# A change to a kernel

A Trainium2 kernel in Tile. Each change is traced through the code before it is run; then its result is given, and at the end why.

## The inputs

From the reference program:

~~~python
D_MODEL = 2048
BATCH = 1
SEQ = 256
DEPTH = 2
DEC_BATCH = 8
DEC_SEQ = 8
PAST_LEN = 256
PAGE_SIZE = 128
HEAD_DIM = 128
EPS = 1e-6
NEG_INF = -1e30
Q_BLOCK = 128
CONV_WIDTH = 31
CONV_BUF = CONV_WIDTH - 1
D_CONV = D_MODEL // 2
POOL_WINDOWS = (2, 4, 8, 16)
N_POOL_GROUPS = len(POOL_WINDOWS)
D_POOL = D_MODEL // 2
POOL_GROUP = D_POOL // N_POOL_GROUPS
POOL_BUF = max(POOL_WINDOWS) - 1
AB_IN = 2 * D_CONV + D_POOL
AB_OUT = D_CONV + D_POOL
NSA_HEADS = (D_MODEL // 2) // HEAD_DIM
NSA_KV_HEADS = 2
NSA_GROUP = NSA_HEADS // NSA_KV_HEADS
NSA_BLOCK = 64
NSA_TOPN = 16
NSA_WINDOW = 512
NSA_BRANCHES = 3
NSA_KV_W = 2 * NSA_KV_HEADS * HEAD_DIM
DSA_HEADS = (D_MODEL // 2) // HEAD_DIM
DSA_KV_HEADS = 2
DSA_GROUP = DSA_HEADS // DSA_KV_HEADS
DSA_KV_W = 2 * DSA_KV_HEADS * HEAD_DIM
IDX_HEADS = 8
IDX_DIM = 64
DSA_TOPK_MAX = 256
CD_IN = sum(CD_SPLITS)
CD_OUT = (NSA_HEADS + DSA_HEADS) * HEAD_DIM
N_ATTN_HEADS = NSA_HEADS + DSA_HEADS
N_BUCKETS = 32
~~~

The reference program's inputs, by name, type and shape:

~~~text
x_prompt: float32 [1, 256, 2048]
x_sample: float32 [8, 8, 2048]
state_conv: float32 [1, 8, 30, 1024]
state_pool: float32 [1, 8, 15, 1024]
cache_nsa_cmp: float32 [1, 20, 128, 2, 2, 128]
cache_nsa_sel: float32 [1, 20, 128, 2, 2, 128]
cache_nsa_win: float32 [1, 8, 256, 2, 2, 128]
cache_dsa_kv: float32 [1, 20, 128, 2, 2, 128]
cache_dsa_idx: float32 [1, 20, 128, 64]
page_table: int32 [8, 2]
norm_mix: float32 [2, 2048]
norm_ffn: float32 [2, 2048]
norm_final: float32 [2048]
ab_w_in: float32 [1, 2048, 3072]
ab_conv_w: float32 [1, 31, 1024]
ab_conv_b: float32 [1, 1024]
ab_ln_g: float32 [1, 1024]
ab_ln_b: float32 [1, 1024]
ab_pool_w: float32 [1, 4, 256, 256]
ab_pool_scale: float32 [1, 1024]
ab_w_out: float32 [1, 2048, 2048]
cd_w_in: float32 [1, 2048, 4704]
cd_w_cmp: float32 [1, 2, 64, 2]
cd_w_out: float32 [1, 2048, 2048]
rel_bias: float32 [32, 16]
ffn_w1: float32 [2, 2048, 8192]
ffn_w2: float32 [2, 8192, 2048]
~~~

## The kernel

This version passes the check below. Parts that the changes do not touch are left out, as marked.

~~~python
import math
from collections import deque
from contextlib import ExitStack
import numpy as np
import concourse.bass as bass
import concourse.tile as tile
from concourse import mybir
from concourse._compat import with_exitstack
F32 = mybir.dt.float32
F32R = mybir.dt.float32r
I32 = mybir.dt.int32
AF = mybir.ActivationFunctionType
ALU = mybir.AluOpType
PSUM = bass.MemoryType.PSUM
D = 2048
NP = 256
NS = 64
N = NP + NS
KT = 16
EPS = 1e-6
CONV_W = 31
WINDOWS = (2, 4, 8, 16)
BIG = 1e30
WR = 4
LATER = 3000
TW = 391
# ... lines 27 to 72 left out
def tile_hybrid_step(ctx: ExitStack, tc: tile.TileContext, a, stop=None):
    nc = tc.nc
    enter = ctx.enter_context
    cp = enter(tc.tile_pool(name="cp", bufs=1))
    wp = enter(tc.tile_pool(name="wp", bufs=3))
    ev = enter(tc.tile_pool(name="ev", bufs=2))
    psmm = enter(tc.tile_pool(name="psmm", bufs=2, space=PSUM))
    ps_t = enter(tc.tile_pool(name="ps_t", bufs=2, space=PSUM))
    Ah = cp.tile([128, KT, N], F32R, name="Ah")
    Al = cp.tile([128, KT, N], F32R, name="Al")
    Bdh = cp.tile([128, 8, N], F32R, name="Bdh")
    Bdl = cp.tile([128, 8, N], F32R, name="Bdl")
    ident = cp.tile([128, 128], F32, name="ident")
    ones_d = cp.tile([128, 1], F32, name="ones_d")
    nc.gpsimd.memset(ones_d, 1.0 / D)
    ones_c = cp.tile([128, 128], F32, name="ones_c")
    nc.gpsimd.memset(ones_c, 1.0 / 1024)
    vec = cp.tile([128, 112], F32, name="vec")
    V_MIX, V_FFN, V_FIN, V_CB, V_LG, V_LB, V_PS = 0, 32, 64, 80, 88, 96, 104
    l0 = ExitStack()
    l0p = l0.enter_context(tc.tile_pool(name="l0", bufs=1))
    xT = l0p.tile([128, KT, N], F32, name="xT")
    Bnh = l0p.tile([128, 8, N], F32R, name="Bnh")
    Bnl = l0p.tile([128, 8, N], F32R, name="Bnl")
    def split8(lo, hi):
        return lambda k: lo[:, k] if k < 8 else hi[:, k - 8]
    Ahk, Alk = (lambda k: Ah[:, k]), (lambda k: Al[:, k])
    Bh, Bl = split8(Bnh, Bdh), split8(Bnl, Bdl)
    dr = enter(tc.tile_pool(name="dr", bufs=1, space=bass.MemoryType.DRAM))
    uid = [0]
    def nm(s):
        uid[0] += 1
        return f"{s}_{uid[0]}"
# ... lines 106 to 108 left out
    for o, i, n in (
        (a["conv_s"][0, :, 0:22], a["state_conv"][0, :, 8:30], 4),
        (a["pool_s"][0, :, 0:7], a["state_pool"][0, :, 8:15], 8),
        (a["nsa_win_s"][0, :, 0:248], a["cache_nsa_win"][0, :, 8:256], 1),
    ):
        copies.extend((o[b : b + n], i[b : b + n]) for b in range(0, 8, n))
    def drain(ns):
        while bg and ns > 0:
            c, f = bg.popleft()
            f()
            ns -= c
    def drain_all():
        while bg:
            bg.popleft()[1]()
    def mm_run(calls):
        for i, (args, kw) in enumerate(calls):
            ins = nc.tensor.matmul(*args, **kw)
            if i:
                tc.keep_in_program_order(ins)
    def unit(*args, first=False, **kw):
        unit_(*args, **kw)
        if first:
            with tc.high_priority(offset=-LATER):
                drain_all()
    def unit_(segs, ncol, k0, nk, Xh, Xl, evac, lo="v", budget=0):
        ps = psmm.tile([128, N], F32, tag="mm", name=nm("mm"))
        for ch in range(nk // 8):
            kk = k0 + ch * 8
            raw = wp.tile([128, 8, 128], F32, tag="wr", bufs=WR, name=nm("wr"))
# ... lines 138 to 145 left out
            for q in range(2):
                q4 = slice(q * 4, q * 4 + 4)
                wh = wp.tile([128, 4, 128], F32R, tag="wh", bufs=4, name=nm("wh"))
                nc.scalar.copy(wh[:, :, :ncol], raw[:, q4, :ncol])
                wl = wp.tile([128, 4, 128], F32R, tag="wl", bufs=4, name=nm("wl"))
                eng = nc.vector if lo == "v" else nc.gpsimd
                eng.tensor_sub(wl[:, :, :ncol], raw[:, q4, :ncol], wh[:, :, :ncol].bitcast(F32))
                xo = ch * 8 + q * 4 + (k0 if nk == 8 else 0)
# ... lines 154 to 166 left out
    def rstd(v):
        s = ev.tile([128, 3], F32, tag="rc1", name=nm("sd"))
        nc.scalar.activation(s, v, AF.Sqrt)
        y = ev.tile([128, 3], F32, tag="rc2", name=nm("y0"))
        nc.vector.reciprocal(y, s)
        nc.vector.tensor_mul(s, y, y)
        nc.vector.scalar_tensor_tensor(s, s, -0.5, v, ALU.mult, ALU.mult)
        nc.vector.scalar_tensor_tensor(y, s, 1.5, y, ALU.add, ALU.mult)
        return y
    def mean_cols(acc, ones):
        ps = ps_t.tile([128, 512], F32, tag="tr", name=nm("ms"))
        v = ev.tile([128, 3], F32, tag="rc0", name=nm("var"))
        nc.gpsimd.memset(v, 1.0)
        for i, p in ((0, 128), (1, 128), (2, 64)):
            for j, t in enumerate(acc):
                nc.tensor.matmul(
                    ps[:p, i : i + 1], t[:, i * 128 : i * 128 + p], ones[:, 0:1], start=j == 0, stop=j == len(acc) - 1
                )
        nc.vector.tensor_scalar_add(v[:, 0:2], ps[:, 0:2], EPS)
        nc.vector.tensor_scalar_add(v[:64, 2:3], ps[:64, 2:3], EPS)
        return v
    def token_row(y):
        ps = ps_t.tile([128, 512], F32, tag="tr", name=nm("rb"))
        for i, p in ((0, 128), (1, 128), (2, 64)):
            nc.tensor.matmul(
                ps[:, i * 128 : i * 128 + p], y[:p, i : i + 1].to_broadcast([p, 128]), ident[:p, :p], start=True, stop=True
            )
        r = ev.tile([128, N], F32, tag="r", bufs=2, name=nm("r"))
        nc.vector.tensor_copy(r, ps[:, :N])
        return r
    class Norm:
        def __init__(self, gcol):
            self.g = gcol
            self.acc = ev.tile([128, N], F32, tag="acc", bufs=1, name=nm("acc"))
        def add(self, k, src, square=True):
            g = vec[:, self.g + k : self.g + k + 1]
            nc.scalar.activation(Ah[:, k], src, AF.Copy, scale=g)
            nc.vector.scalar_tensor_tensor(Al[:, k], src, g, Ah[:, k].bitcast(F32), ALU.mult, ALU.subtract)
            if not square:
                return
            if k == 0:
                nc.scalar.activation(self.acc, src, AF.Square)
            else:
                sq = ev.tile([128, N], F32, tag="sq", name=nm("sq"))
                nc.scalar.activation(sq, src, AF.Square)
                nc.gpsimd.tensor_add(self.acc, self.acc, sq)
        def rstd(self):
            made = []
            def get():
                if not made:
                    made.append(token_row(rstd(mean_cols([self.acc], ones_d))))
                return made[0]
            return get
    def pair(src, c0, k0, nk, Xh, Xl, evac, lo="v", budget=0, first=False, pool=psmm, tag="mm"):
        ps = [pool.tile([128, N], F32, tag=tag, name=nm("mm")) for _ in range(2)]
        for ch in range(nk // 4):
            kk = (k0 + ch * 4) * 128
            raw = wp.tile([128, 8, 128], F32, tag="wr", bufs=WR, name=nm("wr"))
# ... lines 225 to 228 left out
            for q in range(2):
                q2 = slice(q * 2, q * 2 + 2)
                wh = wp.tile([128, 4, 128], F32R, tag="wh", bufs=4, name=nm("wh"))
                wh = wh.rearrange("p (k u) c -> p k (u c)", u=2)
                nc.scalar.copy(wh, raw[:, q2])
                wl = wp.tile([128, 4, 128], F32R, tag="wl", bufs=4, name=nm("wl"))
                wl = wl.rearrange("p (k u) c -> p k (u c)", u=2)
                (nc.vector if lo == "v" else nc.gpsimd).tensor_sub(wl, raw[:, q2], wh.bitcast(F32))
                w.append((wh, wl))
            for u in range(2):
# ... lines 239 to 258 left out
    def ffn(l, r, xT, Bh, Bl, after):
        w1, w2 = a["ffn_w1"][l], a["ffn_w2"][l]
        with tc.tile_pool(name="ps_f", bufs=4, space=PSUM) as ps_f:
            pf = dict(pool=ps_f, tag="mf")
            for q in range(4):
                for j in range(0, KT, 2):
                    def evac(ps, u, j=j):
                        t = ev.tile([128, N], F32, tag="t", name=nm("t"))
                        nc.vector.scalar_tensor_tensor(t, ps, 0.0, r(), ALU.max, ALU.mult)
                        h = ev.tile([128, N], F32, tag="sq", name=nm("h"))
                        nc.scalar.activation(h, t, AF.Square)
                        nc.scalar.copy(Bh(j + u), h)
                        nc.vector.tensor_sub(Bl(j + u), h, Bh(j + u).bitcast(F32))
# ... lines 272 to 275 left out
                    def evac(ps, u, n=n):
                        nc.vector.tensor_add(xT[:, n + u], xT[:, n + u], ps)
                        if q == 3:
                            after(n + u)
                    pair(w2[q * D : (q + 1) * D], n * 128, 0, KT, Bh, Bl, evac, **pf)
    with ExitStack() as ph:
        px = ph.enter_context(ExitStack())
        pxp = px.enter_context(tc.tile_pool(name="px", bufs=1))
        ps_x = px.enter_context(tc.tile_pool(name="ps_x", bufs=4, space=PSUM))
        nc.scalar.dma_start(ident, a["ident"])
        warm = ev.tile([128, 1], F32, tag="rc0", name="warm")
        nc.scalar.activation(warm, ones_d[:, 0:1], AF.Square)
        rows = pxp.tile([32, 128], F32, name="rows")
        nc.scalar.dma_start(rows, a["norm_mix"].rearrange("l (k p) -> (l k) p", p=128))
        xs = []
        for q in range(4):
            xr = pxp.tile([128, 3, 512], F32, tag="xr", bufs=4, name=f"xr{q}")
# ... lines 293 to 296 left out
        pt = ps_t.tile([128, 512], F32, tag="tr", name="pt_vec")
        nc.tensor.transpose(pt[:, :32], rows, ident[:32, :32])
        nc.vector.tensor_copy(vec[:, :32], pt[:, :32])
        ssq = pxp.tile([128, 3, 4], F32, name="ssq", bufs=1)
        nc.gpsimd.memset(ssq, 0.0)
        norm = Norm(V_MIX)
        for k in range(KT):
            xr = xs[k // 4]
            f = slice((k % 4) * 128, (k % 4) * 128 + 128)
            pt = ps_x.tile([128, N], F32, tag="x", name=f"pt_x{k}")
# ... lines 307 to 311 left out
        for q in range(4):
            for i, p in ((0, 128), (1, 128), (2, 64)):
                junk = pxp.tile([128, 512], F32, tag="junk", bufs=1, name=nm("junk"))
                nc.scalar.activation(junk[:p], xs[q][:p, i], AF.Square, accum_out=ssq[:p, i, q : q + 1])
        made = []
        def r():
            if not made:
                v = ev.tile([128, 3], F32, tag="rc0", name="var_x")
                nc.vector.tensor_reduce(v, ssq, mybir.AxisListType.X, ALU.add)
                nc.vector.tensor_scalar(v, v, 1.0 / D, EPS, ALU.mult, ALU.add)
                made.append(token_row(rstd(v)))
            return made[0]
        px.close()
        ps_c = ph.enter_context(tc.tile_pool(name="ps_c", bufs=2, space=PSUM))
        pa = ph.enter_context(tc.tile_pool(name="pa", bufs=1))
        cw = pa.tile([128, 2, 124], F32, name="cw")
        pfix = pa.tile([128, 4, 16], F32, name="pfix")
        def tap(t, c):
            i = t * 8 + c
            return cw[:, i // 124, i % 124 : i % 124 + 1]
        c_all = pa.tile([128, 8, N], F32, name="c_all")
        csum = pa.tile([128, N], F32, name="csum")
        W = a["ab_w_in"][0]
        hold = {}
        def conv_setup():
            rows = pa.tile([80, 128], F32, name="rows_b")
# ... lines 338 to 346 left out
            pt = ps_t.tile([128, 512], F32, tag="tr", name="pt_vec_b")
            nc.tensor.transpose(pt[:, :80], rows, ident[:80, :80])
            nc.vector.tensor_copy(vec[:, 32:], pt[:, :80])
            cwr = pa.tile([124, 2, 128], F32, name="cwr")
# ... lines 351 to 353 left out
            pt = ps_t.tile([128, 512], F32, tag="tr", name="pt_cw")
# ... lines 355 to 358 left out
        def state_out(pt, n, c, which, t0):
            so = pa.tile([64, 256], F32, tag="so", bufs=2, name=nm("so"))
            nc.scalar.copy(so[:n, 0:128], pt[:n, 0:128])
            nc.scalar.copy(so[:, 128:256], pt[:64, 128:256])
            f = slice(c * 128, c * 128 + 128)
            nc.sync.dma_start(a[which + "_p"][0, 0, :, f], so[:n, 0:128])
            nc.sync.dma_start(a[which + "_s"][0, :, t0 : t0 + 8, f], so[:, 128:256])
        def ev_a(ps, c):
            if c == 0:
                conv_setup()
            t = ev.tile([128, N], F32, tag="t", name=nm("at"))
            nc.vector.tensor_mul(t, ps, r())
            hold["a"] = t
        def ev_g(ps, c):
            g = ev.tile([128, N], F32, tag="sq", name=nm("gt"))
            nc.vector.tensor_mul(g, ps, r())
            nc.scalar.activation(g, g, AF.Sigmoid)
            ep = pa.tile([128, 286], F32, tag="ep", bufs=2, name=nm("ep"))
            ea = pa.tile([128, 40, 38], F32, tag="ea", bufs=4, name=nm("ea"))
            es = ea[:, 32:40]
            nc.gpsimd.memset(ep[:, 0:30], 0.0)
            stc = pa.tile([120, 2, 128], F32, tag="stc", bufs=2, name=nm("stc"))
            for h in range(2):
                src = a["state_conv"][0, h * 4 : h * 4 + 4, :, c * 128 : (c + 1) * 128]
                nc.sync.dma_start(stc[:, h], src.rearrange("b t c -> (b t) c"))
            pt = ps_t.tile([128, 512], F32, tag="tr", name=nm("pt_sc"))
# ... lines 385 to 396 left out
            def outs():
                us = pa.tile([128, NS], F32, tag="us", bufs=2, name=nm("us"))
                nc.scalar.copy(us.rearrange("p (b t) -> p b t", b=8), es[:, :, 30:38])
                pt = ps_t.tile([128, 512], F32, tag="tr", name=nm("pt_u"))
                nc.tensor.transpose(pt[:30, 0:128], ep[:, 256:286], ident)
                nc.tensor.transpose(pt[:64, 128:256], us, ident)
                state_out(pt, 30, c, "conv", 22)
            later.append(outs)
            acc = ps_c.tile([128, N], F32, tag="conv", name=nm("cacc"))
            av = acc.rearrange("p (s t) -> p s t", t=8)
            cv = c_all[:, c].rearrange("p (s t) -> p s t", t=8)
            def taps(t):
                e = ea[:, :, t : t + 8]
                if t == 0:
                    nc.vector.tensor_scalar(av, e, tap(0, c), vec[:, V_CB + c : V_CB + c + 1], ALU.mult, ALU.add)
                else:
                    nc.vector.scalar_tensor_tensor(cv if t == CONV_W - 1 else av, e, tap(t, c), av, ALU.mult, ALU.add)
                if t == CONV_W - 1:
                    if c == 0:
                        nc.vector.tensor_copy(csum, c_all[:, 0])
                    else:
                        nc.vector.tensor_add(csum, csum, c_all[:, c])
            for t in range(CONV_W):
                bg.append((470, lambda t=t: taps(t)))
        def ev_v(ps, j):
            g = j // 2
            ep = pa.tile([128, 271], F32, tag="vp", bufs=2, name=nm("vp"))
            es = pa.tile([128, 8, 23], F32, tag="vs", bufs=2, name=nm("vs"))
            nc.gpsimd.memset(ep[:, 0:15], 0.0)
            stp = pa.tile([120, 128], F32, tag="stp", bufs=2, name=nm("stp"))
            src = a["state_pool"][0, :, :, j * 128 : (j + 1) * 128]
            nc.sync.dma_start(stp, src.rearrange("b t c -> (b t) c"))
            pt = ps_t.tile([128, 512], F32, tag="tr", name=nm("pt_sp"))
# ... lines 430 to 434 left out
            def outs():
                us = pa.tile([128, NS], F32, tag="us", bufs=2, name=nm("us"))
                nc.scalar.copy(us.rearrange("p (b t) -> p b t", b=8), es[:, :, 15:])
                pt = ps_t.tile([128, 512], F32, tag="tr", name=nm("pt_v"))
                nc.tensor.transpose(pt[:15, 0:128], ep[:, 256:271], ident)
                nc.tensor.transpose(pt[:64, 128:256], us, ident)
                state_out(pt, 15, j, "pool", 7)
            later.append(outs)
            d = pa.tile([128, N], F32, tag="pd", bufs=1, name=nm("pd"))
            w = WINDOWS[g]
            for e, L, q in ((ep, 271, 0), (es, 23, 1)):
                s, lo = e, 0
                for m in range(g + 1):
                    st = 1 << m
                    lo += st
                    t = pa.tile([128, 271] if q == 0 else [128, 8, 23], F32, tag=f"dbl{q}{m % 2}", name=nm("dbl"))
# ... lines 451 to 463 left out
            dh = pa.tile([128, N], F32R, tag="pdh", bufs=2, name=nm("pdh"))
            dl = pa.tile([128, N], F32R, tag="pdl", bufs=2, name=nm("pdl"))
# ... lines 466 to 470 left out
            raw = wp.tile([128, 8, 128], F32, tag="wr", bufs=WR, name=nm("pw"))
            raw = raw[:, 0:4].rearrange("p (k d) q -> p k (d q)", k=2)
            nc.sync.dma_start(raw, a["ab_pool_w"][0, g].rearrange("(k p) d -> p k d", p=128))
            wh = wp.tile([128, 4, 128], F32R, tag="wh", bufs=4, name=nm("pwh"))
            wh = wh.rearrange("p (k d) q -> p k (d q)", k=2)
            wl = wp.tile([128, 4, 128], F32R, tag="wl", bufs=4, name=nm("pwl"))
            wl = wl.rearrange("p (k d) q -> p k (d q)", k=2)
            nc.scalar.copy(wh, raw)
            nc.gpsimd.tensor_sub(wl, raw, wh.bitcast(F32))
            for o in range(2):
                ps2 = ps_t.tile([128, 512], F32, tag="tr", name=nm("pg"))[:, :N]
# ... lines 482 to 492 left out
        def units_c(c):
            unit([(W, c * 128, 128)], 128, 0, KT, Ahk, Alk, lambda ps: ev_a(ps, c), lo="g", first=True)
            unit([(W, 1024 + c * 128, 128)], 128, 0, KT, Ahk, Alk, lambda ps: ev_g(ps, c), lo="g", first=True)
# ... lines 496 to 501 left out
        W = a["ab_w_out"][0]
        norm = Norm(V_FFN)
        def ev_x(ps, n):
            nc.vector.tensor_add(xT[:, n], xT[:, n], ps)
        def ev_x2(ps, n):
            nc.vector.tensor_add(xT[:, n], xT[:, n], ps)
            norm.add(n, xT[:, n])
        def ln():
            ps = ps_t.tile([128, 512], F32, tag="tr", name="ps_mu")[:, :N]
            nc.tensor.matmul(ps, ones_c, csum, start=True, stop=True)
            vs = pa.tile([128, N], F32, name="vs_acc")
            for c in range(8):
                nc.vector.tensor_sub(c_all[:, c], c_all[:, c], ps)
                if c == 0:
                    nc.scalar.activation(vs, c_all[:, c], AF.Square)
                else:
                    sq = ev.tile([128, N], F32, tag="sq", name=nm("sq"))
                    nc.scalar.activation(sq, c_all[:, c], AF.Square)
                    nc.vector.tensor_add(vs, vs, sq)
            rl = token_row(rstd(mean_cols([vs], ones_c)))
            for c in range(8):
                y = ev.tile([128, N], F32, tag="t", name=nm("lny"))
                nc.vector.tensor_mul(y, c_all[:, c], rl)
                s = ev.tile([128, N], F32, tag="sq", name=nm("lns"))
                nc.scalar.activation(
                    s, y, AF.Silu, scale=vec[:, V_LG + c : V_LG + c + 1], bias=vec[:, V_LB + c : V_LB + c + 1]
                )
                nc.scalar.copy(Bh(c), s)
                nc.vector.tensor_sub(Bl(c), s, Bh(c).bitcast(F32))
        ln()
        for n in range(KT):
            unit([(W, n * 128, 128)], 128, 8, 8, Bh, Bl, lambda ps, n=n: ev_x(ps, n), lo="g", first=True)
        drain_all()
        for n in range(KT):
            unit([(W, n * 128, 128)], 128, 0, 8, Bh, Bl, lambda ps, n=n: ev_x2(ps, n), first=True)
    r = norm.rstd()
    if stop == "mix0":
        nc.sync.dma_start(a["dbg"].rearrange("(k p) t -> p k t", p=128), xT)
        l0.close()
        return
    bps = ExitStack()
    bp = bps.enter_context(tc.tile_pool(name="bp", bufs=1, side="right"))
    rb = bp.tile([33, 16], F32, name="rb")
    nc.gpsimd.memset(rb[32:33], BIG)
    nc.sync.dma_start(rb[0:32], a["rel_bias"])
    nc.gpsimd.tensor_scalar_mul(rb[0:32], rb[0:32], -1.0)
    oh = bp.tile([33, 391], F32, name="oh")
    nc.sync.dma_start(oh, a["oh"])
    pt = ps_t.tile([128, 512], F32, tag="tr", name="pt_oh")
    nc.tensor.matmul(pt[:16, :391], rb, oh, start=True, stop=True)
    tb = bp.tile([16, 391], F32, name="tb")
    nc.vector.tensor_copy(tb, pt[:16, :391])
    tbd = dr.tile([16, 32, TW], F32, name="tbd")
    nc.sync.dma_start(tbd, tb.unsqueeze(1).to_broadcast([16, 32, TW]))
    bps.close()
    norm = Norm(V_MIX + 16)
    xs_d = dr.tile([128, KT, N], F32, name="xs_d")
    def after0(n):
        norm.add(n, xT[:, n])
        nc.sync.dma_start(xs_d[:, n], xT[:, n])
    ffn(0, r, xT, Bh, Bl, after0)
    r = norm.rstd()
    if stop == "ffn0":
        nc.sync.dma_start(a["dbg"].rearrange("(k p) t -> p k t", p=128), xT)
    l0.close()
    if stop == "ffn0":
        return
    ph = ExitStack()
    ps_s = ph.enter_context(tc.tile_pool(name="ps_s", bufs=2, space=PSUM))
    ps_o = ph.enter_context(tc.tile_pool(name="ps_o", bufs=2, space=PSUM))
    cc = ph.enter_context(tc.tile_pool(name="cc", bufs=1, side="right"))
    dp_stack = ExitStack()
    dp = dp_stack.enter_context(tc.tile_pool(name="dp", bufs=1))
    W = a["cd_w_in"][0]
    SC = 128.0**-0.5
    NKV = ("d", "s", "w", "c")
    p_out = {"d": "dsa_kv_p", "s": "nsa_sel_p", "w": "nsa_win_p", "c": "nsa_cmp_p"}
    s_out = {"d": "dsa_kv_s", "s": "nsa_sel_s", "w": "nsa_win_s", "c": "nsa_cmp_s"}
    cache = {"d": "cache_dsa_kv", "s": "cache_nsa_sel", "c": "cache_nsa_cmp"}
    small = cc.tile([128, 56], F32, name="small")
    nc.sync.dma_start(small, a["small"])
    hm, rm, om = small[:, 0:8], small[:, 8:12], small[:, 28:44]
    mk = small[:, 44:52].rearrange("p (q n) -> p q n", q=2)
    esel = cc.tile([64, 2, 128], F32, name="esel")
    nc.sync.dma_start(esel, a["esel"])
    iacc = dp.tile([128, 384], F32, name="iacc")
    nc.sync.dma_start(iacc, a["cmask_p"])
    isc_s = dp.tile([64, 264], F32, name="isc_s")
    nc.sync.dma_start(isc_s, a["cmask_s"])
    em = dp.tile([128, 4, 64], F32, name="em")
    nc.sync.dma_start(em, a["em"])
    emt = dp.tile([64, 4, 128], F32, name="emt")
    nc.sync.dma_start(emt, a["emt"])
    def bias_prompt(hh):
        t = cc.tile([128, 4, 256], F32, tag="nbp", bufs=1, name=nm("nbp"))
        v = tbd[hh : hh + 4]
        for b in range(4):
            src = bass.AP(v.tensor, v.offset + 135 - 32 * b, [[TW - 1, 32], [32 * TW, 4], [1, 256]])
            nc.sync.dma_start(t[b * 32 : b * 32 + 32], src)
        return t
    def bias_sample(hh):
        t = cc.tile([128, 264], F32, tag="nbs", bufs=2, name=nm("nbs"))
        v = tbd[hh : hh + 4]
        for b in range(4):
            nc.sync.dma_start(t[b * 32 : b * 32 + 32], bass.AP(v.tensor, v.offset + 7, [[32 * TW, 4], [TW - 1, 8], [1, 264]]))
        return t
    wc = dp.tile([128, 2, 2], F32, name="wc")
    for h in range(2):
        nc.sync.dma_start(wc[h * 64 : h * 64 + 64], a["cd_w_cmp"][0].rearrange("c j g -> j c g"))
    wz = cc.tile([128, 4, 48], F32, name="wz")
    nc.gpsimd.memset(wz, 0.0)
    for h in range(2):
        sl = slice(h * 64, h * 64 + 64)
        nc.gpsimd.tensor_copy(wz[sl, :, 16 + h], wc[sl].rearrange("p c g -> p (c g)"))
    pg = cc.tile([1, 16], I32, name="pg")
    nc.sync.dma_start(pg, a["page_table"].rearrange("b p -> (b p)").unsqueeze(0))
    pages = {}
    def page(b, p):
        if (b, p) not in pages:
            i = b * 2 + p
            pages[b, p] = nc.sync.value_load(pg[0:1, i : i + 1], min_val=0, max_val=a["cache_dsa_kv"].shape[1] - 1)
        return bass.DynSlice(pages[b, p], 1)
    kiT = dp.tile([128, N], F32, name="kiT")
    mt = dp.tile([128, 3, 96], F32, name="mt")
    gt = cc.tile([128, 3, 24], F32, name="gt")
    ws = dp.tile([128, 3, 8], F32, name="ws")
    grow = cc.tile([128, 2, 2, 3], F32, name="grow")
    wrow = dp.tile([128, 4], F32, name="wrow")
    ew = dp.tile([128, 4, 64], F32, name="ew")
    def ev_misc(ps):
        m = ev.tile([128, N], F32, tag="t", name=nm("misc"))
        nc.vector.tensor_mul(m[:96], ps[:96], r()[:96])
        nc.scalar.copy(kiT[:64], m[:64])
        nc.sync.dma_start(kiT[64:128], kiT[:64])
        pt = ps_t.tile([128, 512], F32, tag="tr", name=nm("pt_m"))
        pv = pt[:, :288].rearrange("p (i c) -> p i c", i=3)
        for i in range(2):
            nc.tensor.transpose(pv[:, i], m[:96, i * 128 : i * 128 + 128], ident[:96, :96])
        nc.tensor.transpose(pv[:64, 2], m[:96, 256:320], ident[:96, :96])
        for q, sl in ((slice(0, 128), slice(0, 2)), (slice(0, 64), slice(2, 3))):
            nc.vector.tensor_copy(mt[q, sl], pv[q, sl])
            nc.scalar.activation(gt[q, sl], mt[q, sl, 72:96], AF.Sigmoid)
            nc.vector.tensor_scalar(ws[q, sl], mt[q, sl, 64:72], 8.0**-0.5, 0.125, ALU.mult, ALU.mult)
        nc.sync.dma_start(a["dsa_idx_p"][0, 0].rearrange("(i p) c -> p i c", p=128), mt[:, 0:2, 0:64])
        nc.sync.dma_start(a["dsa_idx_s"][0].rearrange("b t c -> (b t) c"), mt[:64, 2, 0:64])
        for h in range(2):
            pt = ps_t.tile([128, 512], F32, tag="tr", name=nm("pt_g"))
            nc.tensor.matmul(pt[:, :24], esel[:, h], gt[:64, 2], start=True, stop=True)
            t = ev.tile([128, 2, 3, 4], F32, tag="gsel", name=nm("gsel"))
            for g in range(2):
                nc.vector.tensor_tensor(
                    t[:, g],
                    pt[:, g * 12 : g * 12 + 12].rearrange("p (r c) -> p c r", r=4),
                    rm.unsqueeze(1).to_broadcast([128, 3, 4]),
                    ALU.mult,
                )
            nc.vector.tensor_reduce(grow[:, h], t, mybir.AxisListType.X, ALU.add)
        pt = ps_t.tile([128, 512], F32, tag="tr", name=nm("pt_w"))
        for m_ in range(4):
            nc.tensor.matmul(pt[:, m_ * 8 : m_ * 8 + 8], emt[:, m_], ws[:64, 2], start=True, stop=True)
        t = ev.tile([128, 4, 8], F32, tag="gsel", name=nm("wsel"))
        nc.vector.tensor_tensor(
            t, pt[:, :32].rearrange("p (m h) -> p m h", m=4), hm.unsqueeze(1).to_broadcast([128, 4, 8]), ALU.mult
        )
        nc.vector.tensor_reduce(wrow, t, mybir.AxisListType.X, ALU.add)
        for m_ in range(4):
            nc.vector.tensor_scalar_mul(ew[:, m_], em[:, m_], wrow[:, m_ : m_ + 1])
    qiP = dp.tile([128, 4, NP], F32, name="qiP")
    qiS = dp.tile([128, 8, 4, 8], F32, name="qiS")
    selm = dp.tile([128, 384], F32, name="selm")
    nbsel = {}
    def s_view(ap):
        return ap.rearrange("p (b t) -> p b t", b=8)
    def ev_qi(ps, j):
        nc.vector.tensor_mul(qiP[:, j], ps[:, :NP], r()[:, :NP])
        nc.vector.tensor_mul(qiS[:, :, j], s_view(ps[:, NP:]), s_view(r()[:, NP:]))
    def idx_prompt(h):
        j, p = h // 2, slice(h % 2 * 64, h % 2 * 64 + 64)
        ps = ps_s.tile([128, 392], F32, tag="sc", name=nm("isc"))
        nc.tensor.matmul(ps[:, 0:128], qiP[p, j, 0:128], kiT[p, 0:128], start=True, stop=True)
        nc.tensor.matmul(ps[:, 128:384], qiP[p, j, 128:256], kiT[p, 0:256], start=True, stop=True)
        rl = cc.tile([128, 384], F32, tag="S", bufs=3, name=nm("irl"))
        nc.scalar.activation(rl, ps[:, :384], AF.Relu)
        for q, sl in ((0, slice(0, 128)), (1, slice(128, 384))):
            nc.vector.scalar_tensor_tensor(iacc[:, sl], rl[:, sl], ws[:, q, h : h + 1], iacc[:, sl], ALU.mult, ALU.add)
    def topk(src, n, k, out, width):
        P = src.shape[0]
        st = {"cur": src}
        def rnd(i):
            m8 = dp.tile([128, 8], F32, tag="m8", bufs=2, name=nm("m8"))
            nc.vector.max(m8[:P], st["cur"])
            if k - i * 8 < 8:
                nc.vector.memset(m8[:P, k - i * 8 :], -3e38)
            nx = dp.tile([128, 264], F32, tag="nx", bufs=2, name=nm("nx"))
            nc.vector.match_replace(nx[:P, :width], m8[:P], st["cur"], -3e38)
            st["cur"] = nx[:P, :width]
            if (i + 1) * 8 >= k:
                nc.vector.tensor_scalar(out, st["cur"], -3e38, BIG, ALU.not_equal, ALU.mult)
        for i in range(-(-k // 8)):
            bg.append((700, lambda i=i: rnd(i)))
    isp = {}
    def idx_sample(m):
        kts = []
        def keys(b):
            pgt = dp.tile([128, 2, 2, 64], F32, tag="pgt", bufs=2, name=nm("pgt"))
            for p in range(2):
                pp = page(b, p)
                for d in range(2):
                    nc.sync.dma_start(pgt[:, p, d], a["cache_dsa_idx"][0, pp].rearrange("o p c -> p (o c)"))
            pt = ps_t.tile([128, 512], F32, tag="tr", name=nm("pt_ki"))
            for p in range(2):
                nc.tensor.transpose(pt[:, p * 128 : p * 128 + 128], pgt[:, p].rearrange("p d c -> p (d c)"), ident)
            kt = dp.tile([128, 264], F32, tag="kiTs", bufs=4, name=nm("kiTs"))
            nc.scalar.copy(kt[:, :256], pt[:, :256])
            nc.gpsimd.tensor_copy(kt[:, 256:264], kiT[:, NP + b * 8 : NP + b * 8 + 8])
            kts.append(kt)
        def scores():
            sc = ps_s.tile([128, 392], F32, tag="sc", name=nm("iss"))
            run = []
            for bl in (1, 0):
                for p in range(2):
                    o, ps_ = (bl * 2 + p) * 32, slice(p * 64, p * 64 + 64)
                    q = qiS[ps_, m * 2 + bl].rearrange("p j t -> p (j t)")
                    run.append(((sc[o : o + 32, :264], q, kts[bl][ps_]), dict(start=True, stop=True)))
            mm_run(run)
            rl = cc.tile([128, 384], F32, tag="S", bufs=3, name=nm("isr"))
            nc.scalar.activation(rl[:, :264], sc[:, :264], AF.Relu)
            if m == 0:
                isp["o"] = ps_o.tile([128, 264], F32, tag="o", name=nm("iso"))
            nc.tensor.matmul(isp["o"][:64], ew[:, m], rl[:, :264], start=m == 0, stop=m == 3)
            if m == 3:
                nc.vector.tensor_add(isc_s, isc_s, isp["o"][:64])
        for bl in range(2):
            bg.append((700, lambda b=m * 2 + bl: keys(b)))
        bg.append((700, scores))
    selms = dp.tile([64, 264], F32, name="selms")
    def sel_rows():
        for h in range(2):
            pt = ps_t.tile([128, 512], F32, tag="tr", name=nm("pt_sel"))
            nc.tensor.matmul(pt[:, :264], esel[:, h], selms, start=True, stop=True)
            for g in range(2):
                nbsel[g, h] = dp.tile([128, 264], F32, name=f"nbsel{g}{h}")
                nc.vector.tensor_add(nbsel[g, h], nbsD[g], pt[:, :264])
    kT, vtok, ktok = {}, {}, {}
    def ev_kv(ps, X, i):
        g = i % 2
        if i == 0:
            if X == "d":
                kT[X] = dp.tile([128, 2, N], F32, name="kT_d")
            elif X != "c":
                kT[X] = cc.tile([128, 2, N], F32, name=f"kT_{X}")
            vtok[X] = cc.tile([128, 3, 256], F32, tag="vtok", bufs=3, name=f"vtok_{X}")
            ktok[X] = cc.tile([128, 3, 256], F32, tag="ktok", bufs=1, name=f"ktok_{X}")
        if i < 2 and X != "c":
            f = kT[X][:, g]
        else:
            f = ev.tile([128, N], F32, tag="t", name=nm("kvf"))
        nc.vector.tensor_mul(f, ps, r())
        pt = ps_t.tile([128, 512], F32, tag="tr", name=nm("pt_kv"))
        pv = pt[:, :384].rearrange("p (i c) -> p i c", i=3)
        for j in range(2):
            nc.tensor.transpose(pv[:, j], f[:, j * 128 : j * 128 + 128], ident)
        nc.tensor.transpose(pv[:64, 2], f[:, 256:320], ident)
        dst = (ktok if i < 2 else vtok)[X]
        gs = slice(g * 128, g * 128 + 128)
        nc.scalar.copy(dst[:, 0:2, gs], pv[:, 0:2])
        nc.scalar.copy(dst[:64, 2, gs], pv[:64, 2])
        if i % 2 == 1:
            c = i // 2
            nc.sync.dma_start(
                a[p_out[X]][0, 0, :, c].rearrange("(i p) g d -> p i (g d)", p=128), dst[:, 0:2]
            )
            so = a[s_out[X]][0]
            if X == "w":
                so = so[:, 248:256]
            nc.sync.dma_start(so[:, :, c].rearrange("b t g d -> b t (g d)"), dst[:64, 2])
    qp, qs = {}, {}
    def ev_q(ps, X, h):
        g, rr = h // 4, h % 4
        if rr == 0:
            qs[X, g] = cc.tile([128, 8, 4, 8], F32, tag="qs", bufs=3, name=f"qs_{X}{g}")
        qp[X, h] = cc.tile([128, NP], F32, tag="qp", bufs=8, name=f"qp_{X}{h}")
        nc.vector.scalar_tensor_tensor(qp[X, h], ps[:, :NP], -SC, r()[:, :NP], ALU.mult, ALU.mult)
        nc.vector.scalar_tensor_tensor(
            qs[X, g][:, :, rr], s_view(ps[:, NP:]), -SC, s_view(r()[:, NP:]), ALU.mult, ALU.mult
        )
    def softmax_prompt(ps, nb0, nb1, coef):
        S = cc.tile([128, 384], F32, tag="S", bufs=3, name=nm("S"))
        mn = cc.tile([128, 2], F32, tag="mn", bufs=4, name=nm("mn"))
        sm = cc.tile([128, 2], F32, tag="sm", bufs=4, name=nm("sm"))
        for q, sl, nb in ((0, slice(0, 128), nb0), (1, slice(128, 384), nb1)):
            nc.vector.tensor_tensor_reduce(
                out=S[:, sl], in0=ps[:, sl], in1=nb, op0=ALU.add, op1=ALU.min, scale=1.0, scalar=3e38,
                accum_out=mn[:, q : q + 1],
            )
            nc.scalar.activation(
                S[:, sl], S[:, sl], AF.Exp, bias=mn[:, q : q + 1], scale=-1.0, accum_out=sm[:, q : q + 1]
            )
        nc.vector.reciprocal(sm, sm)
        if coef is not None:
            nc.vector.tensor_mul(sm, sm, coef)
        for q, sl in ((0, slice(0, 128)), (1, slice(128, 384))):
            nc.vector.tensor_scalar_mul(S[:, sl], S[:, sl], sm[:, q : q + 1])
        return S
    def scores_prompt(X, h):
        g = h // 4
        ps = ps_s.tile([128, 392], F32, tag="sc", name=nm("sc"))
        q, k = qp["d" if X == "d" else "n", h], kT[X][:, g]
        nc.tensor.matmul(ps[:, 0:128], q[:, 0:128], k[:, 0:128], start=True, stop=True)
        nc.tensor.matmul(ps[:, 128:384], q[:, 128:256], k[:, 0:256], start=True, stop=True)
        return ps
    def pv_prompt(O, X, h, P, first, last):
        g = h // 4
        pt = ps_t.tile([128, 512], F32, tag="tr", name=nm("ptP"))
        for i in range(3):
            nc.tensor.transpose(pt[:, i * 128 : i * 128 + 128], P[:, i * 128 : i * 128 + 128], ident)
        PT = cc.tile([128, 384], F32, tag="PT", bufs=3, name=nm("PT"))
        nc.scalar.copy(PT, pt[:, :384])
        gs = slice(g * 128, g * 128 + 128)
        nc.tensor.matmul(O[:, 0:256], vtok[X][:, 0, gs], PT[:, 0:256], start=first, stop=False)
        nc.tensor.matmul(O[:, 128:256], vtok[X][:, 1, gs], PT[:, 256:384], start=False, stop=last)
    def evac_o(h_, l_, src):
        nc.scalar.copy(h_, src)
        nc.vector.tensor_sub(l_, src, h_.bitcast(F32))
    nb = {}
    def head_d(h):
        g = h // 4
        if h % 4 == 0:
            nb["d", g] = bias_prompt(8 + g * 4)
        t = nb["d", g]
        def p1():
            bs = dp.tile([128, 384], F32, tag="bs", bufs=2, name=nm("bs"))
            nc.gpsimd.tensor_add(bs[:, 0:128], t[:, h % 4, 128:256], selm[:, 0:128])
            nc.gpsimd.tensor_add(bs[:, 128:384], t[:, h % 4], selm[:, 128:384])
            ps = scores_prompt("d", h)
            P = softmax_prompt(ps, bs[:, 0:128], bs[:, 128:384], None)
            O = ps_o.tile([128, 264], F32, tag="o", name=nm("o"))
            pv_prompt(O, "d", h, P, True, True)
            evac_o(Bdh[:, h, :NP], Bdl[:, h, :NP], O[:, :NP])
        bg.append((2500, p1))
    def kpage(X, b, c, g):
        t = cc.tile([128, 2, 128], F32, tag="kp" if c == 0 else "vp", bufs=4, name=nm("kvp"))
        if X == "w":
            nc.sync.dma_start(t, a["cache_nsa_win"][0, b, :, c, g].rearrange("(o p) d -> p o d", p=128))
        else:
            for p in range(2):
                nc.sync.dma_start(t[:, p], a[cache[X]][0, page(b, p)][:, :, c, g].rearrange("o p d -> p (o d)"))
        return t
    def scores_sample(X, half, g, hold):
        q = "d" if X == "d" else "n"
        def keys(b):
            kp = kpage(X, b, 0, g)
            pt = ps_t.tile([128, 512], F32, tag="tr", name=nm("pt_k"))
            for p in range(2):
                nc.tensor.transpose(pt[:, p * 128 : p * 128 + 128], kp[:, p], ident)
            kt = cc.tile([128, 264], F32, tag="kTs", bufs=4, name=nm("kTs"))
            nc.scalar.copy(kt[:, :256], pt[:, :256])
            nc.gpsimd.tensor_copy(kt[:, 256:264], kT[X][:, g, NP + b * 8 : NP + b * 8 + 8])
            hold["kt", b] = kt
        def scores():
            sc = ps_s.tile([128, 392], F32, tag="sc", name=nm("ssc"))
            run = []
            for b in reversed(range(half * 4, half * 4 + 4)):
                o = b % 4 * 32
                ql = qs[q, g][:, b].rearrange("p r t -> p (r t)")
                run.append(((sc[o : o + 32, :264], ql, hold["kt", b]), dict(start=True, stop=True)))
            mm_run(run)
            hold["sc"] = sc
        return [(300, lambda b=b: keys(b)) for b in range(half * 4, half * 4 + 4)] + [(700, scores)]
    def softmax_sample(X, half, g, hold, br):
        ps = hold["sc"]
        S = cc.tile([128, 384], F32, tag="S", bufs=3, name=nm("Ss"))
        mn = cc.tile([128, 2], F32, tag="mn", bufs=4, name=nm("mns"))
        sm = cc.tile([128, 2], F32, tag="sm", bufs=4, name=nm("sms"))
        bias = nbsel[g, half] if X == "d" else nbs[g]
        nc.vector.tensor_tensor_reduce(
            out=S[:, :264], in0=ps[:, :264], in1=bias, op0=ALU.add, op1=ALU.min, scale=1.0, scalar=3e38,
            accum_out=mn[:, 0:1],
        )
        nc.scalar.activation(S[:, :264], S[:, :264], AF.Exp, bias=mn[:, 0:1], scale=-1.0, accum_out=sm[:, 0:1])
        nc.vector.reciprocal(sm[:, 0:1], sm[:, 0:1])
        if br is not None:
            nc.vector.tensor_mul(sm[:, 0:1], sm[:, 0:1], grow[:, half, g, br : br + 1])
        nc.vector.tensor_scalar_mul(S[:, :264], S[:, :264], sm[:, 0:1])
        nc.vector.tensor_tensor(
            S[:, 320:384].rearrange("p (b t) -> p b t", b=8),
            S[:, 256:264].unsqueeze(1).to_broadcast([128, 8, 8]),
            small[:, 12 + half * 8 : 20 + half * 8].unsqueeze(2).to_broadcast([128, 8, 8]),
            ALU.mult,
        )
        pt = ps_t.tile([128, 512], F32, tag="tr", name=nm("ptPs"))
        for i in range(2):
            nc.tensor.transpose(pt[:, i * 128 : i * 128 + 128], S[:, i * 128 : i * 128 + 128], ident)
        nc.tensor.transpose(pt[:64, 256:384], S[:, 320:384], ident)
        PT = cc.tile([128, 384], F32, tag="PT", bufs=3, name=nm("PTs"))
        nc.scalar.copy(PT[:, :256], pt[:, :256])
        nc.scalar.copy(PT[:64, 256:384], pt[:64, 256:384])
        hold["PT", g] = PT
    def new_o(hold, half=0):
        if half == 0:
            sO[0] = ps_o.tile([128, 512], F32, tag="o", name=nm("so"))
        hold["O"] = sO[0][:, half * 256 : half * 256 + 256]
    sO = {}
    def pv_new(X, g, hold, first):
        gs = slice(g * 128, g * 128 + 128)
        nc.tensor.matmul(
            hold["O"][:, gs], hold["PT", g][:64, 256:384], vtok[X][:64, 2, gs],
            start=first and g == 0, stop=False, skip_group_check=True,
        )
    def pv_pages(X, half, g, hold, last):
        gs = slice(g * 128, g * 128 + 128)
        def load():
            hold["vp"] = [kpage(X, b, 1, g) for b in range(half * 4, half * 4 + 4)]
        def pv():
            run = []
            for p in (1, 0):
                for b in reversed(range(4)):
                    o = b * 32
                    PT = hold["PT", g][:, p * 128 + o : p * 128 + o + 32]
                    run.append((
                        (hold["O"][o : o + 32, gs], PT, hold["vp"][b][:, p]),
                        dict(start=False, stop=last and p == 0, skip_group_check=True),
                    ))
            mm_run(run)
        return [(0, load)], [(700, pv)]
    def evac_sample(half, g, hold, Bh_, Bl_):
        ob = cc.tile([128, 128], F32, tag="ob", bufs=2, name=nm("ob"))
        nc.scalar.copy(ob, hold["O"][:, g * 128 : g * 128 + 128])
        pt = ps_t.tile([128, 512], F32, tag="tr", name=nm("pt_ob"))
        nc.tensor.transpose(pt[:, :128], ob, ident)
        src = pt[:, :128].rearrange("p (b r t) -> p r b t", b=4, r=4)
        t0 = NP + half * 32
        dh, dl = (
            B_[:, g * 4 : g * 4 + 4, t0 : t0 + 32].rearrange("p r (b t) -> p r b t", b=4) for B_ in (Bh_, Bl_)
        )
        nc.scalar.copy(dh, src)
        for rr in range(4):
            nc.vector.tensor_sub(dl[:, rr], src[:, rr], dh[:, rr].bitcast(F32))
    def sample_d(half):
        hold = {}
        def sm(g):
            softmax_sample("d", half, g, hold, None)
            if g == 0:
                new_o(hold)
            pv_new("d", g, hold, True)
        def fin():
            for g in range(2):
                evac_sample(half, g, hold, Bdh, Bdl)
        for g in range(2):
            load, pv = pv_pages("d", half, g, hold, True)
            bg.extend(scores_sample("d", half, g, hold) + load + [(1000, lambda g=g: sm(g))] + pv)
        bg.append((500, fin))
    ckP, cvP, ckS, cvS = {}, {}, {}, {}
    csP = cc.tile([128, 128], F32, name="csP")
    nc.gpsimd.memset(csP, 0.0)
    def comp_prompt():
        for g in range(2):
            gs = slice(g * 128, g * 128 + 128)
            pt = ps_t.tile([128, 512], F32, tag="tr", name=nm("pt_ck"))
            for i in range(2):
                nc.tensor.matmul(pt[:, i * 2 : i * 2 + 2], ktok["c"][:, i, gs], wz[:, g, 16:18], start=True, stop=True)
            ckP[g] = cc.tile([128, 4], F32, name=f"ckP{g}")
            nc.vector.tensor_copy(ckP[g], pt[:, :4])
            pt = ps_t.tile([128, 512], F32, tag="tr", name=nm("pt_cv"))
# ... lines 966 to 969 left out
            cvP[g] = cc.tile([4, 128], F32, name=f"cvP{g}")
            nc.scalar.copy(cvP[g], pt[:4, :128])
    def comp_sample():
        hold = {}
        steps = [(half, g, c) for half in range(2) for g in range(2) for c in range(2)]
        def load(half, g, c):
            hold[half, g, c] = [kpage("c", b, c, g) for b in range(half * 4, half * 4 + 4)]
        def comp(half, g, c):
            if (g, c) == (0, 0):
                hold["ps"] = ps_o.tile([128, 512], F32, tag="o", name=nm("pt_cs"))
# ... lines 980 to 990 left out
        def turn(half):
            ps = hold["ps"]
            t = cc.tile([128, 384], F32, tag="S", bufs=3, name=nm("ckS"))
            nc.scalar.copy(t[:, :256], ps[:, :256])
            cv = cc.tile([128, 256], F32, name=f"cvS{half}")
            nc.scalar.copy(cv, ps[:, 256:512])
            pt = ps_t.tile([128, 512], F32, tag="tr", name=nm("pt_ckT"))
# ... lines 998 to 1000 left out
            for g in range(2):
                ckS[half, g] = cc.tile([128, 16], F32, name=f"ckS{half}{g}")
# ... lines 1003 to 1014 left out
    def gview(g, br):
        return gt[:, 0:2].rearrange("p q (g r c) -> p q g r c", g=2, r=4)[:, :, g, :, br]
    pcT = {}
    def comp_attn_prompt(g):
        t = nb["n", g]
        ps = ps_s.tile([128, 392], F32, tag="sc", name=nm("csc"))
# ... lines 1021 to 1027 left out
        S = cc.tile([128, 2, 4, 4], F32, tag="cS", bufs=2, name=nm("cS"))
        nc.gpsimd.memset(S[:, 0, :, 2:4], BIG)
        nc.vector.tensor_add(S[:, 0, :, 0:2], pv[:, 0, :, 0:2], t[:, :, 191:256:64])
        nc.vector.tensor_add(S[:, 1], pv[:, 1], t[:, :, 63:256:64])
        Sf = S.rearrange("p q r n -> p (q r) n")
        mn = cc.tile([128, 8], F32, tag="cmn", bufs=2, name=nm("cmn"))
# ... lines 1034 to 1038 left out
        sm = cc.tile([128, 8], F32, tag="cmn", bufs=2, name=nm("csm"))
# ... lines 1040 to 1045 left out
    def head_n(h):
        g, rr = h // 4, h % 4
        O = ps_o.tile([128, 264], F32, tag="o", name=nm("on"))
        t = nb["n", g]
        for X, br in (("s", 1), ("w", 2)):
            ps = scores_prompt(X, h)
            P = softmax_prompt(ps, t[:, rr, 128:256], t[:, rr], gview(g, br)[:, :, rr])
            pv_prompt(O, X, h, P, X == "s", False)
        pt = ps_t.tile([128, 512], F32, tag="tr", name=nm("pt_pc"))
        for q in range(2):
            nc.tensor.transpose(pt[:4, q * 128 : q * 128 + 128], pcT[g][:, q, rr], ident)
        T = cc.tile([4, 256], F32, tag="pcT", bufs=2, name=nm("pcT"))
# ... lines 1058 to 1060 left out
    def sample_n(half, g):
        hold = {}
        def comp():
            if half == 0 and g == 0:
                sO[0] = ps_o.tile([128, 512], F32, tag="o", name=nm("so"))
            hold["O"] = sO[0][:, half * 256 : half * 256 + 256]
            ps = ps_s.tile([128, 392], F32, tag="sc", name=nm("scs"))
            ql = qs["n", g][:, half * 4 : half * 4 + 4].rearrange("p b r t -> p (b r t)")
            nc.tensor.matmul(ps[:, :16], ql, ckS[half, g], start=True, stop=True)
            S = cc.tile([128, 4, 4], F32, tag="csS", bufs=2, name=nm("csS"))
# ... lines 1071 to 1075 left out
            mn = cc.tile([128, 2], F32, tag="mn", bufs=4, name=nm("cmns"))
            sm = cc.tile([128, 2], F32, tag="sm", bufs=4, name=nm("csms"))
# ... lines 1078 to 1085 left out
            pt = ps_t.tile([128, 512], F32, tag="tr", name=nm("pt_cp"))
            nc.tensor.transpose(pt[:, :128], csP, ident)
            T = cc.tile([128, 128], F32, tag="ob", bufs=2, name=nm("csT"))
# ... lines 1089 to 1094 left out
        for X, br in (("s", 1), ("w", 2)):
            def sm(X=X, br=br):
                softmax_sample(X, half, g, hold, br)
                pv_new(X, g, hold, False)
# ... lines 1099 to 1107 left out
        for X in ("s", "w"):
# ... lines 1109 to 1120 left out
    def cu(c0, evac, budget=2000):
        unit([(W, c0, 128)], 128, 0, KT, Ahk, Alk, evac, budget=budget)
# ... lines 1123 to 1143 left out
    for X, c0 in (("s", 1536), ("w", 2048)):
# ... lines 1145 to 1148 left out
    x2 = enter(tc.tile_pool(name="x2", bufs=1))
    Bnh1 = x2.tile([128, 8, N], F32R, name="Bnh1")
    Bnl1 = x2.tile([128, 8, N], F32R, name="Bnl1")
    xT1 = x2.tile([128, KT, N], F32, name="xT1")
# ... lines 1153 to 1158 left out
    def heads_n(g):
        def one(h):
            return [(4500, lambda: head_n(h))]
        return [[(2000, lambda: comp_attn_prompt(g))] + one(g * 4)] + [one(h) for h in range(g * 4 + 1, g * 4 + 4)]
# ... lines 1163 to 1178 left out
    W = a["cd_w_out"][0]
    for n in range(KT):
        def evac(ps, n=n):
            nc.vector.tensor_add(xT1[:, n], xT1[:, n], ps)
# ... lines 1183 to 1186 left out
        def evac(ps, n=n):
            nc.vector.tensor_add(xT1[:, n], xT1[:, n], ps)
            norm.add(n, xT1[:, n])
# ... lines 1190 to 1195 left out
    yp = enter(tc.tile_pool(name="yp", bufs=1, side="right"))
    yt = yp.tile([128, 3, D], F32, name="yt")
    acc = ev.tile([128, N], F32, tag="acc", bufs=1, name="acc_f")
    parts = [acc]
    def after1(n):
# ... lines 1201 to 1203 left out
        else:
            sq = ev.tile([128, N], F32, tag="sq", name=nm("sq"))
            nc.scalar.activation(sq, x, AF.Square)
            if n < KT - 1:
                nc.gpsimd.tensor_add(acc, acc, sq)
            else:
                parts.append(sq)
        y = ev.tile([128, N], F32, tag="t", name=nm("yg"))
        nc.vector.tensor_scalar_mul(y, x, vec[:, V_FIN + n : V_FIN + n + 1])
        pt = ps_t.tile([128, 512], F32, tag="tr", name=nm("pt_y"))
# ... lines 1214 to 1237 left out
_INS = [
    "x_prompt", "x_sample", "state_conv", "state_pool", "cache_nsa_cmp", "cache_nsa_sel", "cache_nsa_win",
    "cache_dsa_kv", "cache_dsa_idx", "page_table", "norm_mix", "norm_ffn", "norm_final", "ab_w_in", "ab_conv_w",
    "ab_conv_b", "ab_ln_g", "ab_ln_b", "ab_pool_w", "ab_pool_scale", "ab_w_out", "cd_w_in", "cd_w_cmp", "cd_w_out",
    "rel_bias", "ffn_w1", "ffn_w2",
]
_OUTS = [
# ... lines 1245 to 1253 left out
def kernel(**inputs):
# ... lines 1255 to 1259 left out
    a = {
        n[3:]: nc.dram_tensor(n, v.shape, mybir.dt.from_np(v.dtype), kind="ExternalInput").ap()
        for n, v in arrays.items()
    }
    for n, shape in _OUTS:
        a[n] = nc.dram_tensor(f"out_{n}", shape, F32, kind="ExternalOutput").ap()
# ... lines 1266 to 1270 left out
~~~

## The check

Each version is built for the chip and then run in the instruction-level simulator with its race detector on. The run must end, and the outputs must be finite and agree with the reference within bounds. A version can fail by a data race, a semaphore race, a deadlock, NaN or inf, wrong values, a read of memory that it has not written, or a refusal by the build. The simulator fills memory that was never written with NaN and refuses most reads of bytes that still belong to an earlier tile. Tile gives a tile its slot at its first write; tiles of one tag take their slots in the order in which the code first writes them, while other ready work may be reordered; a deadlock over slots is found when the kernel is built.

## Change 1, to the kernel above

~~~diff
--- before.py
+++ after.py
@@ -619,7 +619,7 @@
     def page(b, p):
         if (b, p) not in pages:
             i = b * 2 + p
-            pages[b, p] = nc.sync.value_load(pg[0:1, i : i + 1], min_val=0, max_val=a["cache_dsa_kv"].shape[1] - 1)
+            pages[b, p] = nc.gpsimd.value_load(pg[0:1, i : i + 1], min_val=0, max_val=a["cache_dsa_kv"].shape[1] - 1)
         return bass.DynSlice(pages[b, p], 1)
     kiT = dp.tile([128, N], F32, name="kiT")
     mt = dp.tile([128, 3, 96], F32, name="mt")
@@ -842,10 +842,10 @@
     def kpage(X, b, c, g):
         t = cc.tile([128, 2, 128], F32, tag="kp" if c == 0 else "vp", bufs=4, name=nm("kvp"))
         if X == "w":
-            nc.sync.dma_start(t, a["cache_nsa_win"][0, b, :, c, g].rearrange("(o p) d -> p o d", p=128))
+            nc.gpsimd.dma_start(t, a["cache_nsa_win"][0, b, :, c, g].rearrange("(o p) d -> p o d", p=128))
         else:
             for p in range(2):
-                nc.sync.dma_start(t[:, p], a[cache[X]][0, page(b, p)][:, :, c, g].rearrange("o p d -> p (o d)"))
+                nc.gpsimd.dma_start(t[:, p], a[cache[X]][0, page(b, p)][:, :, c, g].rearrange("o p d -> p (o d)"))
         return t
     def scores_sample(X, half, g, hold):
         q = "d" if X == "d" else "n"
~~~

### Trace

1. The hunks in order.
 - Hunk 1, `page`: `nc.sync.value_load(pg[0:1, i : i + 1], ...)` becomes `nc.gpsimd.value_load(...)`. It touches the engine that holds up to 16 loaded values, i = b*2+p from 0 to 15, and the reader of `pg` [1, 16] I32.
 - Hunk 2a, `kpage` with X == "w": the load into `t` [128, 2, 128] F32, tag "kp" or "vp", 4 slots each, moves from the SP queue to the Pool queue.
 - Hunk 2b, `kpage` otherwise: the two loads per tile, one per p, move to the Pool queue and index DRAM with `page(b, p)`.
 - No shape, tag, PSUM bank or explicit semaphore changes.

2. Who writes `pg` before the moved read? `nc.sync.dma_start(pg, a["page_table"]...)` writes all 16 entries under that name. The value load reads `pg[0:1, i : i + 1]`: i = 0 for (0,0), i = 7 for (3,1), i = 15 for (7,1), all inside the 16 columns. The read is now on Pool and the write is a DMA issued from SP. `pg` is a pool tile, so Tile records that dependency and places the wait. The operand is SBUF, which Pool may read. This closes.

3. Is the "w" load legal from Pool? Destination `t` is SBUF F32. The source is `cache_nsa_win` in DRAM, rearranged to [128, 2, 128] with an unbroken last dim of 128 elements. There is no transpose, which the Trainium skill's page on DMA engines ties to the SP and ACT queues; a plain copy issued from GpSimd is allowed. Whether `cache_nsa_win` needs a cast cannot matter here, since Pool is the engine that may cast. This closes.

4. Slots of "kp" and "vp". For half 0, `load` in `pv_pages` makes four tiles, b = 0..3, filling all 4 "vp" slots; the next half's b = 4 reuses a slot after the `pv` matmuls have read it. For "kp", `keys(b)` writes one tile and two transposes read it. The order of first writes within a tag is still the code's order. The release waits are Tile's and now land on Pool instead of SP. Can Pool stall behind its own later work? In `keys`, Pool's `tensor_copy(kt[:, 256:264], ...)` follows the load of `kp` and reads `kT`, not the page tile. No cycle appears in the printed lines. Lines 1099-1120 and 980-1014 are left out, so the full interleaving cannot be followed.

5. Where else do the values of `page` go? The cache `pages[b, p]` is shared by every caller. In `kpage` the consumer `nc.gpsimd.dma_start(t[:, p], a[cache[X]][0, page(b, p)]...)` is on Pool and agrees with the producer.

6. The other printed caller is `keys` in `idx_sample`: `pp = page(b, p)`, then `nc.sync.dma_start(pgt[:, p, d], a["cache_dsa_idx"][0, pp].rearrange("o p c -> p (o c)"))`. The diff does not touch it. First trip, m = 0, b = 0, p = 0, d = 0: either this call or an earlier `kpage` fills `pages[0, 0]`, and in both cases through `nc.gpsimd.value_load`. A middle trip, b = 3, p = 1, and the last, b = 7, p = 1, are the same: 8 × 2 × 2 = 32 SP DMAs address DRAM by a value loaded on Pool.

7. Can SP use that value? The Trainium skill's architecture page says that each engine has its own instruction stream, on its own sequencer and program counter, and that engines meet only through semaphores. Values made from registers are kept per engine, and `value_load` was called on one engine. No line loads the page number on SP after the change: `pages` has one entry per (b, p), with no engine in its key. So the address expression of an SP instruction names a Pool register. Tile's semaphores order memory accesses; they do not carry a register to another sequencer.

8. Could call order rescue it? If `kpage` came first, the entry is Pool's; if `keys` came first, the entry is still Pool's. No order gives SP a value of its own.

9. How it shows: lowering the SP DMA must resolve the dynamic offset to an SP register, and none exists, so the expected end is a refusal while the instruction is built. If the builder did accept it, SP would use a register it never loaded, giving a wrong or out-of-range page; that is the weaker alternative. The printed lines do not show the builder's check itself.

10. Weighing: the moved loads and the `pg` read are sound. The mismatch between the Pool value and the 32 SP index loads holds on every schedule and is met before anything runs. The forecast is a refusal by the build.

Verdict before the run: the build refuses it (chance of passing: 4 in 100).

### Result

The version was refused by the build.

~~~text
AssertionError: Invalid engine SP for AP AP(tensor=DRamTensorHandle(name='in_cache_dsa_idx', shape=VecI64([1, 20, 128, 64]), dtype=dt.float32, base_partition=0, manual_sbuf_range=None, manual_base_name=None, donated_from=None), offset=RuntimeValue(val=BinaryOp(left=RuntimeValue(val=RegisterHandle(name="Pool_tmp_load_pg_13637_14470", engine=Pool), min_val=0, max_val=19, guaranteed_mod_val=0, out_of_modulus=1), right=RuntimeValue(val=8192, min_val=8192, max_val=8192, guaranteed_mod_val=0, out_of_modulus=8192), op=mult), min_val=0, max_val=155648, guaranteed_mod_val=0, out_of_modulus=8192), ap=[[64, 128], [1, 64]], const_val=None, runtime_checks=(), dep_tracking_offset=None)
  line 166, in unit_: drain(budget)
  line 118, in drain: f()
  line 735, in <lambda>: bg.append((700, lambda b=m * 2 + bl: keys(b)))
  line 710, in keys: nc.sync.dma_start(pgt[:, p, d], a["cache_dsa_idx"][0, pp].rearrange("o p c -> p (o c)"))
~~~

## Trying a fix

Steps 6, 7 and 9 found this fault: the SP load of `pgt` from `cache_dsa_idx` [1, 20, 128, 64] carries the register `Pool_tmp_load_pg_13637_14470`, times 8192 = 128 × 64. The load must be issued on Pool, the engine that holds the value; `kpage` already does so.

~~~diff
--- before.py
+++ after.py
@@ -708,5 +708,5 @@
                 pp = page(b, p)
                 for d in range(2):
-                    nc.sync.dma_start(pgt[:, p, d], a["cache_dsa_idx"][0, pp].rearrange("o p c -> p (o c)"))
+                    nc.gpsimd.dma_start(pgt[:, p, d], a["cache_dsa_idx"][0, pp].rearrange("o p c -> p (o c)"))
             pt = ps_t.tile([128, 512], F32, tag="tr", name=nm("pt_ki"))
             for p in range(2):
~~~

Both printed consumers of `page` then issue on Pool, where the value is loaded, so the engine test should hold. The copy is float32 into SBUF without a transpose, which Pool may issue. New risks are 16 values held live in Pool registers beside other Pool work, a left-out SP consumer of `page`, and waits for the two `pgt` slots now in Pool's queue. Tile places those waits, so a pass is likely. Chance of passing: 82 in 100.

The patched version passed the check.

The run confirms that every load addressed by `page` now passes the build and the check; the patched version was not run on a chip. The patch cures the fault for the check and keeps all of change 1, but takes the `pgt` loads off the SP queue. "The load must be issued on Pool" is too strong: `page` could also keep a second value, loaded on SP, for `keys`. That was not tried.

## Why change 1 failed

The deciding rule comes from the message: a DMA issued from SP may not take its address from a Pool register. The cache key `(b, p)` holds no engine, so every user of `page` has to issue from the engine that loaded the value. In the kernel before the change, `value_load` and both printed loads indexed by `page` stood on `nc.sync`, which kept that agreement.

On a chip. The build refuses this version, so no program exists and nothing reaches a chip.

The trace in hindsight. The forecast was right, and by the real cause. Steps 6 and 7 decided it, and both hold. The 32 DMAs of step 6 recount as 8 * 2 * 2.

One detail of step 4 is false. In `sample_d` the loop `for g in range(2)` queues the page loads of g = 1 for the same half after those of g = 0, so it is that load, again at b = 0 for half 0, that next reuses a "vp" slot, not b = 4 of the next half. The forecast does not rest on it.

Step 9 left the builder's check as a guess, since no printed line holds it; the message settles that the SP address is refused as the instruction is built. Step 4 could not follow slot order through the left-out lines; the patched version, which keeps the `kpage` loads on Pool, shows no deadlock in the build. What SP would do with such a value, the alternative in step 9, was not run.

To carry over. When a change moves a `value_load` to another engine, list every user of the loaded value, cached ones and those outside the diff included, and check that each DMA addressed by it is issued from that same engine.
